# A change to a kernel

A Trainium2 kernel in Tile. Each change is traced through the code before it is run; then its result is given, and at the end why.

## The inputs

From the reference program:

~~~python
D_MODEL = 1024
BATCH = 1
SEQ = 512
DEPTH = 2
HEAD_DIM = 64
N_HEADS = D_MODEL // HEAD_DIM
SB_HEADS = N_HEADS // 2
NSA_HEADS = N_HEADS - SB_HEADS
NSA_KV_GROUPS = 2
FOX_HEADS = N_HEADS
CMP_LEN = 32
CMP_STRIDE = 16
SEL_LEN = 64
SEL_TOP = 16
WINDOW = 512
N_BRANCH = 3
Q_BLOCK = 128
ROPE_THETA = 500000.0
ROT_DIM = HEAD_DIM // 4
D_FF = 256 * ((8 * D_MODEL // 3 + 255) // 256)
CONV_WIDTH = 3
NORM_EPS = 1e-6
N_EVEN = (DEPTH + 1) // 2
N_ODD = DEPTH // 2
SB_W = SB_HEADS * HEAD_DIM
NSA_QW = NSA_HEADS * HEAD_DIM
NSA_KVW = NSA_KV_GROUPS * HEAD_DIM
EVEN_SPLITS = (SB_W, SB_W, SB_W, NSA_QW) + (NSA_KVW,) * 6 + (NSA_HEADS * N_BRANCH,)
EVEN_IN = sum(EVEN_SPLITS)
FOX_W = FOX_HEADS * HEAD_DIM
ODD_SPLITS = (FOX_W, FOX_W, FOX_W, FOX_HEADS)
ODD_IN = sum(ODD_SPLITS)
N_ATT_HEADS = 8
ATT_W = N_ATT_HEADS * HEAD_DIM
N_IDX_HEADS = 4
IDX_DIM = HEAD_DIM
INDEX_TOPK_MAX = 256
D_SSM = D_MODEL
SSM_HEAD_DIM = 64
N_SSM_HEADS = D_SSM // SSM_HEAD_DIM
N_GROUPS = 2
def setup_inputs(seed=0):
    out = dict(first_inputs(seed))
    for name, value in second_inputs(seed + 1).items():
        if name != "x":
            out[name + "_2"] = value
    return out
def setup_inputs(seed=0):
    import zlib
    import numpy as np
    out = dict(_drawn_inputs(seed))
    spreads = {}
    factors = {'attn_norm': 3.016,
     'ev_cmp_pos_k': 8.0,
     'ffn_conv_b': 3.983,
     'final_norm': 2.742,
     'b_ada_2': 2.801,
     'norm_g_2': 3.016,
     'conv_b_2': 8.0,
     'd_skip_2': 3.855,
     'ssm_norm_g_2': 4.88}
    for name, (base, spread) in spreads.items():
        noise = np.random.default_rng([zlib.crc32(name.encode()), seed]).standard_normal(out[name].shape)
        drawn = base * np.exp(spread * noise) if base else spread * noise
        out[name] = jnp.asarray(drawn.astype(out[name].dtype))
    for name, factor in factors.items():
        out[name] = (out[name] * factor).astype(out[name].dtype)
    return out
~~~

## The kernel

This version passes the check below. Parts that the changes do not touch are left out, as marked.

~~~python
from contextlib import ExitStack
import numpy as np
import concourse.bass as bass
import concourse.tile as tile
from concourse import mybir
F32 = mybir.dt.float32
F32R = mybir.dt.float32r
AF = mybir.ActivationFunctionType
OP = mybir.AluOpType
AX = mybir.AxisListType
ADD, SUB, MUL, MAX, MIN = OP.add, OP.subtract, OP.mult, OP.max, OP.min
BIG = 1.0e30
D = 1024
S = 512
# ... lines 15 to 18 left out
def _cols(v):
    return v.reshape(-1, 128).T
# ... lines 21 to 30 left out
def _constants():
# ... lines 32 to 35 left out
    out["ident"] = (p == c).astype(f)
# ... lines 37 to 39 left out
    mk[:, 384:] = np.where(c > p, f(BIG), f(0))
# ... lines 41 to 47 left out
    cm = np.where(16 * np.arange(32)[None, :] + 31 <= t, f(0), f(BIG)).astype(f)
# ... lines 49 to 52 left out
        inv = np.power(f(theta), -(np.arange(half, dtype=f) * f(2.0) / f(rot))).astype(f)
        ang = (pos.astype(f)[:, None] * inv[None, :]).astype(f)
        cs, sn = np.cos(ang).astype(f), np.sin(ang).astype(f)
        return np.concatenate([cs, cs], 1), np.concatenate([-sn, sn], 1)
    a, b = tables(np.arange(512), 500000.0, 16)
    out["ropea"] = np.concatenate([_tokmajor(a), _tokmajor(b)], 2).reshape(128, 128)
    a, b = tables(np.tile(16 * np.arange(32) + 31, 2), 500000.0, 16)
    out["ropec"] = np.concatenate([a, b], 1)
    a, b = tables(np.arange(512), 10000.0, 64)
    out["roped"] = np.concatenate([_tokmajor(a), _tokmajor(b)], 2).reshape(128, 512)
    return out
def _prep(inp):
    i = {k: np.asarray(v) for k, v in inp.items()}
    o = dict(_constants())
    o["xT"] = i["x"][0].T
    small = [("gA", _cols(i["attn_norm"][0])), ("gB", _cols(i["attn_norm"][1])),
             ("gF0", _cols(i["ffn_norm"][0])), ("gF1", _cols(i["ffn_norm"][1])),
             ("fn", _cols(i["final_norm"])), ("fg", _cols(i["final_g_2"])),
             ("gC", _cols(i["norm_g_2"][0])), ("gD", _cols(i["norm_g_2"][1])),
             ("cvec", _cols(i["c_2"][0])),
             ("bada0", _cols(i["b_ada_2"][0])), ("bada1", _cols(i["b_ada_2"][1]))]
# ... lines 74 to 85 stand in the diff
    sq, sk, sv, nq = (w[:, 512 * j:512 * (j + 1)] for j in range(4))
    kc, vc, ksl, vsl, kwn, vwn = (w[:, 2048 + 128 * j:2048 + 128 * (j + 1)] for j in range(6))
    g = w[:, 2816:2840]
    o["a_t"] = _tiles(np.concatenate(
        [np.concatenate([sq[:, 128 * p:128 * p + 128], sk[:, 128 * p:128 * p + 128]], 1) for p in range(4)]
        + [kc, vc], 1))
    groups = [sv[:, :256], sv[:, 256:]]
    for e in range(2):
        c = slice(64 * e, 64 * e + 64)
        groups += [nq[:, 256 * e:256 * e + 256], np.concatenate([ksl[:, c], kwn[:, c], vsl[:, c], vwn[:, c]], 1)]
    o["a_m"] = np.stack([_halves(np.concatenate([m, g[:, 4 * j:4 * j + 4]], 1)) for j, m in enumerate(groups)])
    o["a_pe"] = np.stack([i[n][0].reshape(16, 128).T for n in ("ev_cmp_pos_k", "ev_cmp_pos_v")])
    o["a_cw"] = np.stack([_rows(i[n][0]).reshape(128, 1024) for n in ("ev_cmp_w_k", "ev_cmp_w_v")])
    def out_halves(wo):
        r = _rows(wo).reshape(128, 2, 4, 4, 256)
        return r.transpose(1, 3, 0, 2, 4).reshape(2, 4, 128, 1024)
    o["a_o"] = out_halves(i["ev_w_out"][0])
    w = i["od_w_in"][0]
    q, k, v, f = w[:, :1024], w[:, 1024:2048], w[:, 2048:3072], w[:, 3072:]
    o["b_t"] = _tiles(np.concatenate(
        [np.concatenate([q[:, 128 * p:128 * p + 128], k[:, 128 * p:128 * p + 128]], 1) for p in range(8)], 1))
# ... lines 107 to 109 left out
    for l in range(2):
        w = i["ffn_w_in"][l]
        a, b = _tiles(w[:, :2816]), _tiles(w[:, 2816:])
        o[f"f_i{l}"] = np.stack([a, b], 1)
        w2 = i["ffn_w_out"][l]
        o[f"f_oa{l}"] = np.stack([_tiles(w2[:1024]), _tiles(w2[1024:2048])])
        o[f"f_ob{l}"] = _tiles(w2[2048:])
        w = i["w_in_2"][l]
        offs = np.cumsum([0, 512, 64, 64, 512, 256, 64, 4, 1024, 1536, 16, 1024, 1024])
        q, k, v, ga, qi, ki, wi, z, xbc, dt, gla, gls = (w[:, offs[j]:offs[j + 1]] for j in range(12))
        o[f"c_m0{l}"] = _halves(np.concatenate([qi, wi], 1))
        o[f"c_m1{l}"] = _halves(np.concatenate([ki, k, v, dt], 1))
        o[f"c_mq{l}"] = np.stack([_halves(q[:, :256]), _halves(q[:, 256:])])
        o[f"c_mz{l}"] = np.stack([_halves(z[:, 256 * j:256 * j + 256]) for j in range(4)])
        o[f"c_x{l}"] = _tiles(xbc)
        o[f"c_ga{l}"] = _tiles(ga)
        o[f"c_gla{l}"] = _tiles(gla)
        o[f"c_gls{l}"] = _tiles(gls)
        o[f"c_ba{l}"] = _tiles(i["w_branch_a_2"][l])
        o[f"c_bs{l}"] = out_halves(i["w_branch_s_2"][l])
        o[f"c_o{l}"] = _tiles(i["w_out_2"][l])
        o[f"ada{l}"] = i["w_ada_2"][l].reshape(8, 128, 3, 1024).transpose(0, 2, 1, 3)
    return {k: np.ascontiguousarray(v) for k, v in o.items()}
# ... lines 133 to 139 stand in the diff
class Core:
    def __init__(s, tc, ctx, a):
        s.tc, s.nc, s.a = tc, tc.nc, a
        e = ctx.enter_context
        s.const = e(tc.tile_pool(name="const", bufs=1))
        s.up = e(tc.tile_pool(name="up", bufs=1))
        s.wp = e(tc.tile_pool(name="wp", bufs=1))
        s.np = e(tc.tile_pool(name="np", bufs=1))
        s.dp = e(tc.tile_pool(name="dram", bufs=1, space=bass.MemoryType.DRAM))
        s.ps = e(tc.tile_pool(name="ps", bufs=1, space=bass.MemoryType.PSUM))
        s.consts()
    def pool(s, name, bufs=1, side="left"):
        return s.tc.tile_pool(name=name, bufs=bufs, side=side, reuse_waits="tile")
    def new_x(s):
        s.xes = ExitStack()
        p = s.xes.enter_context(s.pool("x", side="right"))
        s.x = [p.tile([128, S], F32, name=f"x{m}") for m in range(8)]
    def bank(s, tag, bufs=None):
        return s.ps.tile([128, 512], F32, tag=tag, name="ps_" + tag, bufs={"d": 3, "s": 2, "t": 2, "o": 1}[tag])
    def ctile(s, name, shape, dt=F32):
        return s.const.tile(shape, dt, name="c_" + name)
# ... lines 161 to 164 left out
    def consts(s):
# ... lines 166 to 171 left out
        sm = s.load("small", [128, NSMALL])
        s.sm = {n: sm[:, o:o + w] for n, (o, w) in SMALL.items()}
        s.ident = s.load("ident", [128, 128])
# ... lines 175 to 182 left out
        rv = s.a["rowv"]
        n = rv.shape[1]
        s.rowv = s.ctile("rowv", [128, n])
        nc.scalar.dma_start(s.rowv, bass.AP(tensor=rv.tensor, offset=rv.offset, ap=[[0, 128], [1, n]]))
# ... lines 187 to 202 left out
    def spread(s, h, rows):
        r = slice(64 * (h % 2), 64 * (h % 2) + 64)
        return s.oneh[r, h // 2], rows[r, :]
    def piece(s, src, n):
# ... lines 207 to 210 left out
        nc.sync.dma_start(ws[:, :n], src)
        nc.scalar.activation(wh[:, :n], ws[:, :n], AF.Copy)
        nc.vector.tensor_tensor(wl[:, :n], ws[:, :n], wh[:, :n].bitcast(F32), SUB)
# ... lines 214 to 219 left out
    def dense_t(s, src, xs, out=None, nm=1):
        nk = len(xs)
        n = 128 * nm
        wh, wl = s.piece(src, nk * n)
        outs = []
        for j in range(nm):
            o = s.bank("d")
            for q, (xh, xl) in enumerate(xs):
                w = slice(q * n + j * 128, q * n + j * 128 + 128)
                s.mm3(o, wh[:, w], wl[:, w], xh, xl, q == 0, q == nk - 1)
            outs.append(o)
        return outs[0] if nm == 1 else outs
# ... lines 232 to 241 left out
    def split(s, hi, lo, src, scale=None):
        nc = s.nc
        if scale is None:
            nc.scalar.activation(hi, src, AF.Copy)
            nc.vector.tensor_tensor(lo, src, hi.bitcast(F32), SUB)
        else:
            nc.scalar.activation(hi, src, AF.Copy, scale=scale)
            nc.vector.scalar_tensor_tensor(lo, src, scale, hi.bitcast(F32), op0=MUL, op1=SUB)
    def u(s):
        return list(zip(s.uh, s.ul))
    def sumsq(s, np, scale=None, tag="acc"):
        nc = s.nc
        acc = np.tile([128, S], F32, tag=tag, name="acc")
        for m in range(8):
            kw = {} if scale is None else {"scale": scale[:, m:m + 1]}
            if m == 0:
                nc.scalar.activation(acc, s.x[m], AF.Square, **kw)
            else:
                sq = np.tile([128, S], F32, tag="sq", name="sq", bufs=2)
                last = nc.scalar.activation(sq, s.x[m], AF.Square, **kw)
                nc.vector.tensor_tensor(acc, acc, sq, ADD)
# ... lines 263 to 269 left out
    def rsqrt(s, out, ss, n, tp, shape, tag, last=None):
# ... lines 271 to 276 left out
        s.after(pre, nc.scalar.activation(t, ss, AF.Ln, scale=1.0 / n, bias=s.eps[:p]))
        nc.scalar.activation(out, t, AF.Exp, scale=-0.5)
        nc.vector.tensor_tensor(t, out, out, MUL)
        nc.vector.scalar_tensor_tensor(t, ss, n * 1e-6, t, op0=ADD, op1=MUL)
        nc.vector.tensor_scalar(t, t, -0.5 / n, 1.5, op0=MUL, op1=ADD)
        nc.vector.tensor_tensor(out, out, t, MUL)
    def norm_late(s, g, tok=False):
        for m in range(8):
            s.split(s.uh[m], s.ul[m], s.x[m], s.sm[g][:, m:m + 1])
# ... lines 286 to 295 left out
    def norm_mod(s, l, fn):
        nc, mod = s.nc, s.mod[l]
        xs = s.dp.tile([8, 128, S], F32, name=f"xs{l}")
        with s.pool("nt", side="right") as p:
# ... lines 300 to 302 left out
            if fn is None:
                s.rsqrt(r1, s1, D, p, [128, S], "n", last)
                rr = r1
                for m in range(8):
                    nc.scalar.dma_start(xs[m], s.x[m])
            else:
                f = s.sm[fn]
# ... lines 310 to 319 left out
            for m in range(8):
                t = p.tile([128, S], F32, tag="hn", name="hn", bufs=2)
                nc.vector.scalar_tensor_tensor(t, s.x[m], cm[:, m:m + 1], rr, op0=MUL, op1=MUL)
                nc.scalar.activation(s.uh[m], t, AF.Identity, bias=mod[:, m:m + 1])
                nc.vector.scalar_tensor_tensor(s.ul[m], t, mod[:, m:m + 1], s.uh[m].bitcast(F32), op0=ADD, op1=SUB)
            if fn is not None:
                for m in range(8):
                    nc.vector.scalar_tensor_tensor(s.x[m], s.x[m], f[:, m:m + 1], r1, op0=MUL, op1=MUL)
                    nc.scalar.dma_start(xs[m], s.x[m])
        s.xes.close()
        return xs
    def norm_out(s, g):
        with s.pool("nt", side="right") as p:
# ... lines 333 to 335 left out
            for m in range(8):
                s.nc.vector.scalar_tensor_tensor(s.x[m], s.x[m], s.sm[g][:, m:m + 1], rb, op0=MUL, op1=MUL)
                (s.nc.sync, s.nc.scalar)[m % 2].dma_start(s.a["out"][m * 128:(m + 1) * 128, :], s.x[m])
    def add_x(s, m, o):
        s.nc.vector.tensor_tensor(s.x[m], s.x[m], o, ADD)
    def ffn(s, l, filler):
        nc = s.nc
        s.norm_late(f"gF{l}")
        cw = s.sm[f"fcw{l}"].rearrange("p (t w) -> p t w", w=4)
        with s.pool(f"ffn{l}", 2) as wk:
            gt = {}
            u = s.u()
            def pair(p):
                pa = s.dense_t(s.a[f"f_i{l}"][p, 0], u)
                pb = s.dense_t(s.a[f"f_i{l}"][p, 1], u)
                av = wk.tile([128, S], F32, tag="av", name="av")
                bv = wk.tile([128, S], F32, tag="bv", name="bv")
                cv = wk.tile([128, S], F32, tag="cv", name="cv")
                nc.vector.tensor_tensor(av, pa, s.rb, MUL)
                nc.scalar.activation(cv, av, AF.Identity, scale=cw[:, p, 2:3], bias=cw[:, p, 3:4])
                nc.vector.scalar_tensor_tensor(cv[:, 1:], av[:, :511], cw[:, p, 1:2], cv[:, 1:], op0=MUL, op1=ADD)
                nc.vector.scalar_tensor_tensor(cv[:, 2:], av[:, :510], cw[:, p, 0:1], cv[:, 2:], op0=MUL, op1=ADD)
                nc.vector.tensor_tensor(bv, pb, s.rb, MUL)
                nc.scalar.activation(cv, cv, AF.Silu)
                nc.vector.tensor_tensor(bv, bv, cv, MUL)
# ... lines 361 to 366 left out
            def out(grp):
                ks = [gt[p] for p in ((0, 8), (8, 16), (16, 22))[grp] and range(*((0, 8), (8, 16), (16, 22))[grp])]
                for m in range(8):
                    src = s.a[f"f_oa{l}"][grp, m] if grp < 2 else s.a[f"f_ob{l}"][m]
                    s.add_x(m, s.dense_t(src, ks))
# ... lines 372 to 382 left out
    def ada(s, l, pool):
# ... lines 384 to 387 left out
        if l == 0:
            s.csil = s.ctile("csil", [128, 8])
            nc.scalar.activation(s.csil, s.sm["cvec"], AF.Silu)
        acc = pool.tile([128, 3072], F32, name="adacc", tag="adacc")
        for k in range(8):
            for j in range(3):
# ... lines 394 to 398 left out
                else:
                    nc.vector.scalar_tensor_tensor(acc[:, c], ws[:, :1024], s.csil[:, k:k + 1], acc[:, c],
                                                   op0=MUL, op1=ADD)
# ... lines 402 to 405 left out
        nc.vector.tensor_tensor(mod, o[:, :24], s.sm[f"bada{l}"], ADD)
        nc.vector.scalar_tensor_tensor(mod[:, 8:16], mod[:, 8:16], 1.0, s.sm["gCD"[0] + "CD"[l]], op0=ADD, op1=MUL)
# ... lines 408 to 412 left out
    def smax_head(s, q, k, r, mask, V, O, first, last, gate=None, extra=None):
        nc, p = s.nc, s.hp
        mn = p.tile([128, 4], F32, tag="mn", name="mn", bufs=3)
        sm = p.tile([128, 4], F32, tag="smm", name="smm", bufs=3)
        P = []
        for i in range(4):
# ... lines 419 to 425 left out
            nc.vector.tensor_tensor_reduce(pt, b[:, :n], mask(i), 1.0, 3.0e38, ADD, MIN, mn[:, i:i + 1])
            nc.scalar.activation(pt, pt, AF.Exp, scale=-1.0, bias=mn[:, i:i + 1], accum_out=sm[:, i:i + 1])
            P.append(pt)
        rs = p.tile([128, 4], F32, tag="rcp", name="rcp", bufs=3)
        nc.vector.reciprocal(rs, sm)
# ... lines 431 to 434 left out
        for j in range(4):
            w = (4 - j) * 128
            b = s.bank("t")
            for i in range(j, 4):
                nc.tensor.transpose(b[:, (i - j) * 128:(i - j + 1) * 128], P[i][:, j * 128:(j + 1) * 128], s.ident)
# ... lines 440 to 444 left out
    def fold_out(s, O, dst):
# ... lines 446 to 448 left out
        nc.vector.tensor_tensor(dst, O[0:64, :], t, ADD)
    def sb_head(s, q, k, r, V, O):
        nc, p = s.nc, s.hp
        sp, A = {}, {}
        for i in (3, 2, 1, 0):
# ... lines 454 to 459 left out
            nc.scalar.activation(e[:, :w], e[:, :w], AF.Exp, scale=-1.0)
            nc.scalar.activation(e[:, :w], e[:, :w], AF.Ln, bias=s.one)
            nc.vector.scalar_tensor_tensor(e[:, :w], Z[:, :w], 0.0, e[:, :w], op0=MAX, op1=ADD)
            nc.gpsimd.affine_select(out=e[:, :128], in_=e[:, :128], compare_op=OP.is_gt, fill=0.0, base=0,
                                    pattern=[[1, 128]], channel_multiplier=-1)
# ... lines 465 to 467 left out
            sp[i] = (h, l)
            for j in range(3, i - 1, -1):
                T = s.ntri if j == i else s.nones
                o = Z[:, (j - i) * 128:w]
                nc.tensor.matmul(o, T, sp[j][0], start=False, stop=False, skip_group_check=True)
                nc.tensor.matmul(o, T, sp[j][1], start=False, stop=j == i, skip_group_check=True)
            a = s.wt("sba")
            nc.scalar.activation(a[:, :w], Z[:, :w], AF.Exp)
            nc.gpsimd.affine_select(out=a[:, :128], in_=a[:, :128], compare_op=OP.is_gt, fill=0.0, base=0,
                                    pattern=[[1, 128]], channel_multiplier=-1)
# ... lines 478 to 484 left out
    def rope16(s, p, x, nh, tab):
# ... lines 486 to 489 left out
        def tb(o, w):
            return tab[:, o:o + w].rearrange("p (h w) -> p h w", h=1).to_broadcast([n, nh, w])
# ... lines 492 to 494 left out
        nc.vector.tensor_tensor(x[:, :, 0:16], a, b, ADD)
    def vsplit(s, dst, src, scale):
        nh = dst.shape[1]
        s.split(dst[:, :, 0, :], dst[:, :, 1, :], src.rearrange("p (h d) -> p h d", h=nh), scale)
    def out_half(s, src, ks):
        for mp in range(4):
            o = s.dense_t(src[mp], ks, nm=2)
            s.add_x(2 * mp, o[0])
            s.add_x(2 * mp + 1, o[1])
    def layer_a(s):
# ... lines 505 to 508 left out
        with s.pool("la", 1) as p:
# ... lines 510 to 522 left out
            def qk_pair(src, j, sign):
                r = []
                for e, sc in ((0, sign * 0.125), (1, 1.0)):
                    o = s.dense_t(src[2 * j + e], u)
# ... lines 527 to 530 left out
                    r.append((h, l))
# ... lines 532 to 545 left out
            for pr in range(4):
                if pr % 2 == 0:
                    sv_chunk(pr // 2)
                q, k = qk_pair(a["a_t"], pr, 1.0)
                V = sv[pr // 2]
                def mk(b, pr=pr, q=q, k=k, V=V):
                    hh = (2 * pr + b) % 4
                    return lambda O: s.sb_head(q, k, slice(64 * b, 64 * b + 64),
                                               lambda i: V[:, i, hh].rearrange("p a d -> p (a d)"), O)
                ot.append(o_pair(f"sb{pr}", [mk(0), mk(1)]))
# ... lines 556 to 559 left out
            with s.pool("cmp", 1) as cp:
# ... lines 561 to 563 left out
                for e in range(2):
                    cw = cp.tile([128, 16, 64], F32, tag="cw", name="cw")
                    nc.sync.dma_start(cw.rearrange("p a b -> p (a b)"), a["a_cw"][e])
                    o = s.dense_t(a["a_t"][8 + e], u)
# ... lines 568 to 582 left out
                    for g in range(2):
                        nc.scalar.activation(cT[:, g], cs[:, g].to_broadcast([64, 4, 32]), AF.Identity, bias=pc)
                    if e == 0:
# ... lines 586 to 588 left out
                        nc.tensor.transpose(b[:64, :64], k0, s.ident[:64, :64])
# ... lines 590 to 594 left out
                        nc.tensor.transpose(b[:, :64], kt.rearrange("p a d -> p (a d)"), s.ident[:64, :64])
                        s.split(kch, kcl, b[:, :64])
                    else:
                        for g in range(2):
                            b = s.bank("t")
                            nc.tensor.transpose(b[:, :64], cT[:, g].rearrange("p a c -> p (a c)"), s.ident[:64, :64])
# ... lines 601 to 609 left out
            def to_heads(tk, e, scale=None):
                b = s.bank("t")
                for t in range(4):
                    nc.tensor.transpose(b[:, t * 128:(t + 1) * 128],
                                        tk[t][:, 2 * e:2 * e + 2, :].rearrange("p h d -> p (h d)"), s.ident)
                h, l = qk_tile(), qk_tile()
                s.split(h, l, b, scale)
                return h, l
            ot = []
            for g in range(2):
                tq, tkk = [], []
                V = p.tile([128, 4, 2, 2, 64], F32R, tag="V", name="V", bufs=2)
                def ev_q(t, o):
                    x = s.wt("tq", (128, 4, 64))
                    nc.scalar.activation(x, o[:, :256].rearrange("p (h d) -> p h d", h=4), AF.Copy, scale=rt[:, t:t + 1])
                    s.rope16(p, x, 4, s.ropea[:, 32 * t:32 * t + 32])
                    tq.append(x)
                def ev_k(t, o):
                    x = s.wt("tkk", (128, 4, 64))
                    for e in range(2):
                        nc.scalar.activation(x[:, e::2], o[:, :128].rearrange("p (h d) -> p h d", h=2), AF.Copy,
                                             scale=rt[:, t:t + 1])
                    s.rope16(p, x, 4, s.ropea[:, 32 * t:32 * t + 32])
                    tkk.append(x)
                    s.vsplit(V[:, t], o[:, 128:256], rt[:, t:t + 1])
                tok_chunk(2 + 2 * g, ev_q)
                qT = [to_heads(tq, pr, -0.125) for pr in range(2)]
# ... lines 637 to 640 left out
                nc.scalar.activation(gf, gates[:, :, 12 * g:12 * g + 12], AF.Exp, scale=-1.0)
                nc.vector.tensor_scalar(gf, gf, 1.0, None, op0=ADD)
                nc.vector.reciprocal(gf, gf)
                pc = []
                for i in range(4):
# ... lines 646 to 648 left out
                    cmk = s.cmask[:, 32 * i:32 * i + 32].rearrange("p (h c) -> p h c", h=1).to_broadcast([128, 2, 32])
                    for hb in range(2):
# ... lines 651 to 655 left out
                        nc.vector.tensor_tensor(w[:, hb::2], b[:, :64].rearrange("p (h c) -> p h c", h=2), cmk, ADD)
                    m4 = p.tile([128, 4, 1], F32, tag="m4", name="m4", bufs=2)
                    nc.vector.tensor_reduce(m4, w, op=MIN, axis=AX.X)
                    nc.vector.tensor_tensor(w, m4.to_broadcast([128, 4, 32]), w, SUB)
                    nc.scalar.activation(w, w, AF.Exp)
                    nc.vector.tensor_reduce(m4, w, op=ADD, axis=AX.X)
# ... lines 662 to 665 left out
                    nc.vector.tensor_tensor(w, w, m4.to_broadcast([128, 4, 32]), MUL)
                    pc.append(w)
                b = s.bank("t")
                for i in range(4):
                    nc.tensor.transpose(b[:, i * 128:(i + 1) * 128], pc[i].rearrange("p h c -> p (h c)"), s.ident)
                pcT = [s.wt("pcT", dt=F32R) for _ in "hl"]
                s.split(pcT[0], pcT[1], b)
                for pr in range(2):
                    def mk(b, pr=pr):
                        h = 2 * pr + b
                        r = slice(64 * b, 64 * b + 64)
                        c = slice(32 * h, 32 * h + 32)
                        def f(O):
# ... lines 679 to 681 left out
                            for e in range(2):
                                s.smax_head(qT[pr], kT[e], r, lambda i: s.mk[:, 384 - 128 * i:],
# ... lines 684 to 686 left out
                    ot.append(o_pair(f"nsa{g}{pr}", [mk(0), mk(1)]))
            es.close()
            s.out_half(a["a_o"][1], ot)
    def softplus(s, p, out, x, n, neg=False):
# ... lines 691 to 695 left out
        nc.scalar.activation(e, e, AF.Exp, scale=-1.0)
        nc.vector.tensor_scalar(uu, e, 1.0, None, op0=ADD)
        nc.vector.scalar_tensor_tensor(t, uu, -1.0, e, op0=ADD, op1=SUB)
# ... lines 699 to 701 left out
        nc.vector.tensor_tensor(e, e, t, SUB)
        nc.vector.tensor_scalar(t, x, -1.0 if neg else 1.0, 0.0, op0=MUL, op1=MAX)
        nc.vector.tensor_tensor(out, e, t, ADD)
    def bcast_rows(s, p, name, rows):
# ... lines 706 to 708 left out
        for o in (0, 64):
            nc.scalar.activation(c[o:o + 16, :], rows[0:16, :], AF.Copy)
            nc.vector.tensor_tensor(c[o + 32:o + 48, :], rows[0:16, :], c[0:16, :].bitcast(F32), SUB)
        return c
    def layer_b(s):
# ... lines 714 to 717 left out
        with s.pool("lb", 1) as p:
# ... lines 719 to 722 left out
            def v_chunk(j):
                v = p.tile([128, 4, 4, 2, 64], F32R, tag="V", name="V", bufs=2)
                Vs[j] = v
                def ev(t, o):
                    s.vsplit(v[:, t], o[:, :256], rt[:, t:t + 1])
                    if j == 0:
                        nc.vector.scalar_tensor_tensor(fl[:, t], o[:, 256:272], rt[:, t:t + 1], s.rowv[:, 0:16],
                                                       op0=MUL, op1=ADD)
# ... lines 731 to 736 left out
            def qk_pair(j):
                r = []
                for e, sc in ((0, -0.125), (1, 1.0)):
                    o = s.dense_t(a["b_t"][2 * j + e], u)
# ... lines 741 to 744 left out
                    r.append((h, l))
                return r
            ot = []
            for pr in range(8):
                if pr % 2 == 0:
                    v_chunk(pr // 2)
                if pr == 0:
# ... lines 752 to 756 left out
                        nc.tensor.matmul(b[:16, j * 128:], lf[:, 16 * j:16 * j + 16], s.tri[:, :512 - j * 128],
                                         start=j == 0, stop=j == 3)
                    cum = s.bcast_rows(p, "cum", b)
                q, k = qk_pair(pr)
                V = Vs[pr // 2]
                f = s.wt("of")
                for b in range(2):
                    h = 2 * pr + b
                    O = s.bank("o")
                    s.smax_head(q, k, slice(64 * b, 64 * b + 64), lambda i: s.mk[:, 384 - 128 * i:],
                                lambda j: V[:, j, h % 4].rearrange("p a d -> p (a d)"), O, True, True,
                                extra=s.spread(h, cum))
                    s.fold_out(O, f[64 * b:64 * b + 64, :])
                hh = p.tile([128, S], F32R, tag="oth", name="oth", bufs=5)
                ll = p.tile([128, S], F32R, tag="otl", name="otl", bufs=5)
                s.split(hh, ll, f)
                ot.append((hh, ll))
                if pr % 4 == 3:
                    s.out_half(a["b_o"][pr // 4], ot[-4:])
    def layer_c(s, l, fn=None):
        nc, a = s.nc, s.a
# ... lines 778 to 785 stand in the diff
            hw = p.tile([128, 12, 5], F32, name="hw")
            nc.vector.tensor_scalar(hw, scw, 0.5, None, op0=MUL)
            def rope(dst, src, nh, t):
                cs = s.roped[:, 128 * t:128 * t + 128]
                x = src.rearrange("p (h d) -> p h d", h=nh)
                b = p.tile([128, 4, 64], F32, tag="rp", name="rp", bufs=2)[:, :nh]
                def tb(o, w):
                    return cs[:, o:o + w].rearrange("p (h w) -> p h w", h=1).to_broadcast([128, nh, w])
                nc.vector.tensor_tensor(dst, x, tb(0, 64), MUL)
                nc.vector.tensor_tensor(b[:, :, 0:32], x[:, :, 32:64], tb(64, 32), MUL)
                nc.vector.tensor_tensor(b[:, :, 32:64], x[:, :, 0:32], tb(96, 32), MUL)
                nc.vector.tensor_tensor(dst, dst, b, ADD)
            qtok = [p.tile([128, 8, 64], F32, name=f"qtok{t}") for t in range(4)]
            kT = [p.tile([128, S], F32R, name=f"kT{e}") for e in "hl"]
            V = p.tile([128, 4, 2, 64], F32R, name="Vd")
            sel = {i: p.tile([128, (i + 1) * 128], F32, name=f"sel{i}") for i in (1, 2, 3)}
            dtr = p.tile([128, 4, 16], F32, name="dtr")
            ms = [p.tile([128, S], F32, name=f"ms{m}") for m in range(8)]
            with s.pool(f"ix{l}", 1) as ip:
                kitok, qitok = [], []
                wis = ip.tile([128, 4, 4], F32, name="wis")
                def ev1(t, o):
# ... lines 808 to 812 left out
                    kitok.append(x2)
                    s.split(V[:, t, 0], V[:, t, 1], o[:, 128:192])
                    nc.vector.tensor_tensor(dtr[:, t], o[:, 192:208], dtb, ADD)
                s.dense_m(a[f"c_m1{l}"], 208, ev1)
                kiT = [ip.tile([128, S], F32R, name=f"kiT{e}") for e in "hl"]
                for e, dst in ((0, kiT), (1, kT)):
                    b = s.bank("t")
                    for t in range(4):
                        nc.tensor.transpose(b[:, t * 128:(t + 1) * 128],
                                            kitok[t][:, e].rearrange("p h d -> p (h d)"), s.ident)
                    s.split(dst[0], dst[1], b)
                def ev0(t, o):
                    x = ip.tile([128, 4, 64], F32, name=f"qi{t}")
                    rope(x, o[:, 0:256], 4, t)
                    qitok.append(x)
# ... lines 828 to 830 left out
                for pr in range(2):
                    b = s.bank("t")
                    for t in range(4):
                        nc.tensor.transpose(b[:, t * 128:(t + 1) * 128],
                                            qitok[t][:, 2 * pr:2 * pr + 2, :].rearrange("p h d -> p (h d)"), s.ident)
                    h = ip.tile([128, S], F32R, name=f"qih{pr}")
                    lo = ip.tile([128, S], F32R, name=f"qil{pr}")
                    s.split(h, lo, b, 0.125)
                    qiT.append((h, lo))
                for i in (1, 2, 3):
                    n = (i + 1) * 128
                    sc = sel[i]
                    for h in range(4):
# ... lines 844 to 851 left out
                        else:
                            rl = ip.tile([128, S], F32, tag="rl", name="rl", bufs=2)
                            nc.scalar.activation(rl[:, :n], b[:, :n], AF.Relu)
                            nc.vector.scalar_tensor_tensor(sc, rl[:, :n], w, sc, op0=MUL, op1=ADD)
                    nc.gpsimd.affine_select(out=sc[:, n - 128:], in_=sc[:, n - 128:], compare_op=OP.is_ge, fill=-BIG,
                                            base=0, pattern=[[-1, 128]], channel_multiplier=1)
            SENT = -3.0e38
            def topk():
                for i in (1, 2, 3):
                    for _ in range(16):
                        m8 = p.tile([128, 8], F32, tag="m8", name="m8", bufs=2)
                        nc.vector.max(m8, sel[i])
                        nc.vector.match_replace(sel[i], m8, sel[i], SENT)
                        yield
                    nc.vector.tensor_scalar(sel[i], sel[i], SENT, BIG, op0=OP.not_equal, op1=MUL)
            tk = topk()
            def step(n=1):
                for _ in range(n):
                    next(tk, None)
            dt = p.tile([128, 64], F32, name="dt")
            s.softplus(p, dt, dtr.rearrange("p t h -> p (t h)"), 64)
            na = p.tile([128, 16], F32, name="na")
            nc.scalar.activation(na, alog, AF.Exp)
            adt = p.tile([128, 4, 16], F32, name="adt")
            nc.vector.scalar_tensor_tensor(adt, dt.rearrange("p (t h) -> p t h", h=16), -1.0,
                                           na.rearrange("p (t h) -> p t h", t=1).to_broadcast([128, 4, 16]),
                                           op0=MUL, op1=MUL)
            adf = adt.rearrange("p t h -> p (t h)")
            b = s.bank("t")
            nc.tensor.matmul(b[:, 0:64], s.tri[:, 0:128], adf, start=True, stop=True)
# ... lines 882 to 887 stand in the diff
            nc.vector.tensor_tensor(dst_, b[:, 64:128], acs, SUB)
            nc.scalar.activation(dst_, dst_, AF.Exp)
            cd = p.tile([128, 64], F32, name="cd")
            nc.scalar.activation(cd, b[:, 64:128], AF.Exp)
            b = s.bank("t")
            for c in range(4):
                nc.tensor.transpose(b[:16, c * 128:(c + 1) * 128], acs[:, 16 * c:16 * c + 16], s.ident)
            acr = s.bcast_rows(p, "acr", b)
            def q_chunk(j):
                def ev(t, o):
                    rope(qtok[t][:, 4 * j:4 * j + 4, :], o[:, 0:256], 4, t)
                s.dense_m(a[f"c_mq{l}"][j], 256, ev)
            def bc(v, c, h0, nh, w):
# ... lines 901 to 909 stand in the diff
                    return s.mk[:, 384:] if i == 0 else sel[i]
                def gate_s(m):
                    o = s.dense_t(a[f"c_gls{l}"][m], u)
# ... lines 913 to 927 stand in the diff
                            O = s.bank("o")
                            s.smax_head((qh, ql), kT, slice(64 * hb, 64 * hb + 64), smask,
                                        lambda j: V[:, j].rearrange("p a d -> p (a d)"), O, True, True)
                            s.fold_out(O, f[64 * hb:64 * hb + 64, :])
                        o = s.dense_t(a[f"c_ga{l}"][pr], u)
                        th = s.wt("gth")
                        nc.scalar.activation(th, o, AF.Tanh, scale=0.5)
                        nc.vector.scalar_tensor_tensor(th, th, 1.0, o, op0=ADD, op1=MUL)
                        nc.vector.scalar_tensor_tensor(f, f, 0.5, th, op0=MUL, op1=MUL)
                        h = op.tile([128, S], F32R, name=f"oah{pr}")
# ... lines 938 to 949 stand in the diff
                    for m in range(8):
                        o = s.dense_t(a[f"c_ba{l}"][m], oa)
                        th = sg[m]
                        nc.vector.scalar_tensor_tensor(th, th, 1.0, o, op0=ADD, op1=MUL)
                        nc.vector.tensor_tensor(th, ms[m], th, ADD)
                        h = ap.tile([128, S], F32R, name=f"mgh{m}")
                        lo = ap.tile([128, S], F32R, name=f"mgl{m}")
                        s.split(h, lo, th, 0.5)
                        mg.append((h, lo))
                    for m in range(8):
# ... lines 960 to 966 stand in the diff
        nc.scalar.dma_start(gsb, bass.AP(tensor=gr.tensor, offset=gr.offset + l * D + g * S, ap=[[0, 128], [1, S]]))
        def conv_to(j, dst):
            o = s.dense_t(a[f"c_x{l}"][j], u)
            cv = sp.tile([128, S], F32, tag="cv", name="cv", bufs=3)
            th = sp.tile([128, S], F32, tag="cv", name="th", bufs=3)
            nc.scalar.activation(cv, o, AF.Identity, scale=hw[:, j, 3:4], bias=hw[:, j, 4:5])
            for d in (1, 2, 3):
                nc.vector.scalar_tensor_tensor(cv[:, d:], o[:, :S - d], hw[:, j, 3 - d:4 - d], cv[:, d:],
# ... lines 975 to 992 stand in the diff
        nc.scalar.activation(Bt.rearrange("p c n -> p (c n)"), b, AF.Copy)
# ... lines 994 to 1022 stand in the diff
                nc.vector.scalar_tensor_tensor(z[t], th, 1.0, o[:, :256], op0=ADD, op1=MUL)
            s.dense_m(a[f"c_mz{l}"][2 * g + hf], 256, ev)
            prev = None
            for c in range(4):
                t = slice(c * 128, c * 128 + 128)
                b = s.bank("t")
                for j in range(2):
                    nc.tensor.transpose(b[:, j * 128:(j + 1) * 128], xs[j][:, t], s.ident)
                b3 = b[:, :256].rearrange("p (h d) -> p h d", h=4)
# ... lines 1032 to 1050 stand in the diff
                    s3 = st[:, :256].rearrange("p (h d) -> p h d", h=4)
                    nx = sp.tile([128, 4, 64], F32, tag="prev", name="prev", bufs=2)
                    if c == 0:
                        nc.scalar.activation(nx, s3, AF.Copy)
                    else:
                        nc.vector.tensor_tensor(nx, prev, bc(cd, c, h0, 4, 64), MUL)
# ... lines 1057 to 1066 stand in the diff
        s.rsqrt(r1, s1, 512, sp, [128, 4], "y", last)
        for c in range(4):
            yf = Y[c].rearrange("p h d -> p (h d)")
            nc.vector.scalar_tensor_tensor(yf, yf, r1[:, c:c + 1], gsb, op0=MUL, op1=MUL)
            b = s.bank("t")
            for j in range(4):
                nc.tensor.transpose(b[:, j * 128:(j + 1) * 128], yf[:, j * 128:(j + 1) * 128], s.ident)
            t = slice(c * 128, c * 128 + 128)
            s.split(yT[0][:, :, t], yT[1][:, :, t], b.rearrange("p (j t) -> p j t", j=4))
        ys = [(yT[0][:, j], yT[1][:, j]) for j in range(4)]
        for mp in range(4):
            o = s.dense_t(a[f"c_bs{l}"][g, mp], ys, nm=2)
            for e in range(2):
                m = 2 * mp + e
                if g == 0:
                    nc.scalar.activation(ms[m], o[e], AF.Copy)
                else:
                    nc.vector.tensor_tensor(ms[m], ms[m], o[e], ADD)
    def store(s):
        for m in range(8):
            s.nc.sync.dma_start(s.a["out"][m * 128:(m + 1) * 128, :], s.x[m])
PARTS = ("A", "F0", "B", "F1", "C", "D", "N2")
def _body(tc, a, parts=PARTS):
    with ExitStack() as ctx:
        s = Core(tc, ctx, a)
        for part in parts:
# ... lines 1093 to 1102 left out
            else:
                l = "CD".index(part)
                if l not in getattr(s, "mod", {}):
                    with s.pool(f"ada{l}") as p:
                        if l:
                            s.csil = s.ctile("csil", [128, 8])
                            s.nc.scalar.activation(s.csil, s.sm["cvec"], AF.Silu)
# ... lines 1110 to 1128 left out
~~~

## The check

Each version is built for the chip and then run in the instruction-level simulator with its race detector on. The run must end, and the outputs must be finite and agree with the reference within bounds. A version can fail by a data race, a semaphore race, a deadlock, NaN or inf, wrong values, a read of memory that it has not written, or a refusal by the build. The simulator fills memory that was never written with NaN and refuses most reads of bytes that still belong to an earlier tile. Tile gives a tile its slot at its first write; tiles of one tag take their slots in the order in which the code first writes them, while other ready work may be reordered; a deadlock over slots is found when the kernel is built. The race detector takes semaphore waits and drains, with what follows from them, as order. Queue order serves between TensorE's matmuls and transposes, except in the row-tile case below; on another engine it does not order a compute instruction's write after an earlier compute instruction's read, whatever the distance. It also counts as data races, when nothing orders them, two engines on one PSUM bank and 32-partition quadrant, reads included; two matmuls from different row tiles of one tiling mode into one bank and quadrant; and two Pool instructions in which different Q7 cores both read or both write the same 16 partitions, the cores being counted from each operand's start partition. A wait on an engine's compute instruction covers its earlier compute instructions. Most reads of SBUF or PSUM bytes last written under another tensor's name are refused, padding included.

## Change 1, to the kernel above

~~~diff
--- before.py
+++ after.py
@@ -74,12 +74,13 @@
     for l in range(2):
         w = np.concatenate([i["ffn_conv_w"][l], i["ffn_conv_b"][l][None]], 0)
         small.append((f"fcw{l}", w.reshape(4, 22, 128).transpose(2, 1, 0).reshape(128, 88)))
+        small.append((f"dsk{l}", _cols(np.repeat(i["d_skip_2"][l], 64))))
         w = np.concatenate([i["conv_w_2"][l], i["conv_b_2"][l][None]], 0)
         small.append((f"scw{l}", w.reshape(5, 12, 128).transpose(2, 1, 0).reshape(128, 60)))
     o["small"] = np.concatenate([a for _, a in small], 1)
     rows = [("bf", i["od_b_f"][0])]
     for l in range(2):
-        rows += [(f"dtb{l}", i["dt_bias_2"][l]), (f"alog{l}", i["a_log_2"][l]), (f"dsk{l}", i["d_skip_2"][l])]
+        rows += [(f"dtb{l}", i["dt_bias_2"][l]), (f"alog{l}", i["a_log_2"][l])]
     o["rowv"] = np.concatenate([a for _, a in rows])[None]
     o["ssmg"] = i["ssm_norm_g_2"]
     w = i["ev_w_in"][0]
@@ -133,7 +134,7 @@
 SMALL = {}
 _off = 0
 for _n, _w in ([("gA", 8), ("gB", 8), ("gF0", 8), ("gF1", 8), ("fn", 8), ("fg", 8), ("gC", 8), ("gD", 8),
-                ("cvec", 8), ("bada0", 24), ("bada1", 24), ("fcw0", 88), ("scw0", 60), ("fcw1", 88), ("scw1", 60)]):
+                ("cvec", 8), ("bada0", 24), ("bada1", 24), ("fcw0", 88), ("dsk0", 8), ("scw0", 60), ("fcw1", 88), ("dsk1", 8), ("scw1", 60)]):
     SMALL[_n] = (_off, _w)
     _off += _w
 NSMALL = _off
@@ -778,8 +779,8 @@
         mod = s.mod[l]
         xsave = s.norm_mod(l, fn)
         u = s.u()
-        o0 = 16 + 48 * l
-        dtb, alog, dsk = (s.rowv[:, o0 + 16 * j:o0 + 16 * j + 16] for j in range(3))
+        o0 = 16 + 32 * l
+        dtb, alog = (s.rowv[:, o0 + 16 * j:o0 + 16 * j + 16] for j in range(2))
         scw = s.sm[f"scw{l}"].rearrange("p (t w) -> p t w", w=5)
         with s.pool(f"lc{l}", 1) as p:
             s.load_onehot(p)
@@ -882,6 +883,8 @@
             nc.tensor.matmul(b[:, 64:128], s.ones, adf, start=True, stop=True)
             acs = p.tile([128, 64], F32, name="acs")
             nc.vector.tensor_copy(acs, b[:, 0:64])
+            nacs = p.tile([128, 64], F32, name="nacs")
+            nc.vector.tensor_scalar(nacs, b[:, 0:64], -1.0, None, op0=MUL)
             eac = p.tile([128, 64], F32, name="eac")
             nc.scalar.activation(eac, acs, AF.Exp)
             dst_ = p.tile([128, 64], F32, name="dst")
@@ -901,9 +904,16 @@
                 return v[:, 16 * c + h0:16 * c + h0 + nh].rearrange("p (h w) -> p h w", w=1).to_broadcast([128, nh, w])
             with s.pool(f"sd{l}", 1) as sp:
                 gr = a["ssmg"]
+                identr = sp.tile([128, 128], F32R, name="identr")
+                nc.vector.tensor_copy(identr, s.ident)
+                later = sp.tile([128, S], F32R, name="later")
+                t = sp.tile([128, S], F32, tag="cv", name="lt", bufs=3)
+                nc.vector.memset(t, 0.0)
+                nc.gpsimd.affine_select(out=t, in_=t, compare_op=OP.is_ge, fill=-BIG, base=0,
+                                        pattern=[[0, 4], [1, 128]], channel_multiplier=-1)
+                nc.vector.tensor_copy(later, t)
                 for g in range(2):
-                    s.ssd_group(l, g, p, sp, hw, dt, acs, eac, dst_, cd, acr, dsk, gr, step, q_chunk, ms, bc)
-            step(1000)
+                    s.ssd_group(l, g, p, sp, hw, dt, nacs, eac, dst_, cd, acr, identr, later, gr, step, q_chunk, ms, bc)
             with s.pool(f"oa{l}", 1) as op:
                 oa, sg = [], []
                 def smask(i):
@@ -913,15 +923,24 @@
                     th = s.wt("gth")
                     nc.scalar.activation(th, o, AF.Tanh, scale=0.5)
                     nc.vector.scalar_tensor_tensor(ms[m], th, 1.0, ms[m], op0=ADD, op1=MUL)
+                def gate_a(m):
+                    o = s.dense_t(a[f"c_gla{l}"][m], u)
+                    th = op.tile([128, S], F32, name=f"sg{m}")
+                    nc.scalar.activation(th, o, AF.Tanh, scale=0.5)
+                    sg.append(th)
                 with s.pool(f"at{l}", 1) as ap:
                     s.heads_pool(ap, of=2, gth=2, fold=1, p=2, pth=2, ptl=2)
+                    for m in range(8):
+                        gate_s(m)
+                        step(6)
+                    step(1000)
                     for pr in range(4):
                         b = s.bank("t")
                         for t in range(4):
                             nc.tensor.transpose(b[:, t * 128:(t + 1) * 128],
                                                 qtok[t][:, 2 * pr:2 * pr + 2, :].rearrange("p h d -> p (h d)"), s.ident)
-                        qh = ap.tile([128, S], F32R, tag="qh", name="qh", bufs=1)
-                        ql = ap.tile([128, S], F32R, tag="ql", name="ql", bufs=1)
+                        qh = ap.tile([128, S], F32R, tag="qh", name="qh", bufs=2)
+                        ql = ap.tile([128, S], F32R, tag="ql", name="ql", bufs=2)
                         s.split(qh, ql, b, -0.125)
                         f = s.wt("of")
                         for hb in range(2):
@@ -938,12 +957,8 @@
                         lo = op.tile([128, S], F32R, name=f"oal{pr}")
                         s.split(h, lo, f)
                         oa.append((h, lo))
-                        for m in (2 * pr, 2 * pr + 1):
-                            gate_s(m)
-                            o = s.dense_t(a[f"c_gla{l}"][m], u)
-                            th = op.tile([128, S], F32, name=f"sg{m}")
-                            nc.scalar.activation(th, o, AF.Tanh, scale=0.5)
-                            sg.append(th)
+                        gate_a(2 * pr)
+                        gate_a(2 * pr + 1)
                 s.new_x()
                 with s.pool(f"mg{l}", 1) as ap:
                     mg = []
@@ -960,7 +975,7 @@
                         nc.scalar.dma_start(s.x[m], xsave[m])
                         o = s.dense_t(a[f"c_o{l}"][m], mg)
                         nc.vector.scalar_tensor_tensor(s.x[m], o, mod[:, 16 + m:17 + m], s.x[m], op0=MUL, op1=ADD)
-    def ssd_group(s, l, g, p, sp, hw, dt, acs, eac, dst_, cd, acr, dsk, gr, step, q_chunk, ms, bc):
+    def ssd_group(s, l, g, p, sp, hw, dt, nacs, eac, dst_, cd, acr, identr, later, gr, step, q_chunk, ms, bc):
         nc, a = s.nc, s.a
         u = s.u()
         gsb = sp.tile([128, S], F32, tag="gsb", name="gsb")
@@ -975,18 +990,17 @@
                                                op0=MUL, op1=ADD)
             nc.scalar.activation(th, cv, AF.Tanh)
             nc.vector.scalar_tensor_tensor(dst, th, 1.0, cv, op0=ADD, op1=MUL)
-            step()
-        BT = sp.tile([128, S], F32, tag="BT", name="BT")
-        CT = sp.tile([128, S], F32, tag="CT", name="CT")
+        BT = sp.tile([128, S], F32, tag="BT", name="BT", bufs=2)
+        CT = sp.tile([128, S], F32, tag="CT", name="CT", bufs=2)
         conv_to(8 + g, BT)
         conv_to(10 + g, CT)
         cbp = s.bank("t")
         for c in range(4):
             t = slice(c * 128, c * 128 + 128)
             nc.tensor.matmul(cbp[:, t], BT[:, t], CT[:, t], start=True, stop=True)
-        cb = sp.tile([128, 4, 128], F32, tag="cb", name="cb")
+        cb = sp.tile([128, 4, 128], F32, tag="cb", name="cb", bufs=2)
         nc.scalar.activation(cb.rearrange("p c n -> p (c n)"), cbp, AF.Copy)
-        Bt = sp.tile([128, 4, 128], F32, tag="Bt", name="Bt")
+        Bt = sp.tile([128, 4, 128], F32, tag="Bt", name="Bt", bufs=2)
         b = s.bank("t")
         for c in range(4):
             nc.tensor.transpose(b[:, c * 128:(c + 1) * 128], BT[:, c * 128:(c + 1) * 128], s.ident)
@@ -994,29 +1008,31 @@
         yT = [sp.tile([128, 4, S], F32R, tag=f"yT{e}", name="yT") for e in "hl"]
         Y = [sp.tile([128, 8, 64], F32, tag=f"Y{c}", name="Y") for c in range(4)]
         ysum = sp.tile([128, 4, 2], F32, tag="ysum", name="ysum")
+        dd = sp.tile([128, 4, 128], F32, tag="dd", name="dd")
+        for j in range(4):
+            dc = s.sm[f"dsk{l}"][:, 4 * g + j:4 * g + j + 1]
+            nc.vector.tensor_scalar(dd[:, j], s.ident, dc, None, op0=MUL)
         for hf in range(2):
             h0 = 8 * g + 4 * hf
             M = []
             for h in range(4):
                 b = s.bank("s")
-                nc.tensor.matmul(b, *s.spread(h0 + h, acr), start=True, stop=True)
-                m = sp.tile([128, 4, 128], F32, tag="M", name="M", bufs=4)
-                col = acs.rearrange("p (c h) -> p c h", h=16)[:, :, h0 + h:h0 + h + 1].to_broadcast([128, 4, 128])
-                nc.vector.tensor_tensor(m, b.rearrange("p (c l) -> p c l", c=4), col, SUB)
-                nc.gpsimd.affine_select(out=m, in_=m, compare_op=OP.is_ge, fill=-BIG, base=0,
-                                        pattern=[[0, 4], [1, 128]], channel_multiplier=-1)
-                nc.scalar.activation(m, m, AF.Exp)
+                nc.tensor.matmul(b, *s.spread(h0 + h, acr), start=True, stop=False)
+                nc.tensor.matmul(b, identr, later, start=False, stop=True)
+                m = sp.tile([128, 4, 128], F32, tag="M", name="M", bufs=5)
+                for c in range(4):
+                    nc.scalar.activation(m[:, c], b[:, c * 128:c * 128 + 128], AF.Exp,
+                                         bias=nacs[:, 16 * c + h0 + h:16 * c + h0 + h + 1])
                 nc.vector.tensor_tensor(m, m, cb, MUL)
                 M.append(m)
-                step()
             xs = []
             for j in range(2):
-                t = sp.tile([128, S], F32, tag=f"xs{j}", name="xs")
+                t = sp.tile([128, S], F32, tag=f"xs{j}", name="xs", bufs=2)
                 conv_to(4 * g + 2 * hf + j, t)
                 xs.append(t)
             if g == 0:
                 q_chunk(hf)
-            z = [sp.tile([128, 256], F32, tag=f"z{t}", name="z") for t in range(4)]
+            z = [sp.tile([128, 256], F32, tag=f"z{t}", name="z", bufs=1) for t in range(4)]
             def ev(t, o):
                 th = sp.tile([128, 256], F32, tag="ysq", name="zt", bufs=1)
                 nc.scalar.activation(th, o[:, :256], AF.Tanh, scale=0.5)
@@ -1032,19 +1048,20 @@
                 xd = sp.tile([128, 4, 64], F32, tag="xd", name="xd", bufs=2)
                 nc.vector.tensor_tensor(xd, b3, bc(dt, c, h0, 4, 64), MUL)
                 y = Y[c][:, 4 * hf:4 * hf + 4]
-                nc.vector.tensor_tensor(y, b3, bc(dsk, 0, h0, 4, 64), MUL)
                 yd = s.bank("s")
-                for h in range(4):
-                    nc.tensor.matmul(yd[:, 64 * h:64 * h + 64], M[h][:, c], xd[:, h], start=True, stop=True)
-                nc.vector.tensor_tensor(y, y, yd[:, :256].rearrange("p (h d) -> p h d", h=4), ADD)
+                for j in range(2):
+                    nc.tensor.matmul(yd[:, j * 128:(j + 1) * 128], xs[j][:, t], dd[:, 2 * hf + j], start=True, stop=False)
+                    for h in (2 * j, 2 * j + 1):
+                        nc.tensor.matmul(yd[:, 64 * h:64 * h + 64], M[h][:, c], xd[:, h], start=False, stop=h % 2 == 1)
+                yd3 = yd[:, :256].rearrange("p (h d) -> p h d", h=4)
                 if c:
                     yo = s.bank("s")
                     nc.tensor.matmul(yo[:, :256], CT[:, t], prev.rearrange("p h d -> p (h d)"), start=True, stop=True)
-                    w = sp.tile([128, 4, 64], F32, tag="w", name="w", bufs=2)
+                    w = sp.tile([128, 4, 64], F32, tag="w", name="w", bufs=3)
                     nc.vector.tensor_tensor(w, yo[:, :256].rearrange("p (h d) -> p h d", h=4), bc(eac, c, h0, 4, 64), MUL)
-                    nc.vector.tensor_tensor(y, y, w, ADD)
+                    nc.vector.tensor_tensor(w, w, yd3, ADD)
                 if c < 3:
-                    xdd = sp.tile([128, 4, 64], F32, tag="w", name="xdd", bufs=2)
+                    xdd = sp.tile([128, 4, 64], F32, tag="w", name="xdd", bufs=3)
                     nc.vector.tensor_tensor(xdd, xd, bc(dst_, c, h0, 4, 64), MUL)
                     st = s.bank("s")
                     nc.tensor.matmul(st[:, :256], Bt[:, c], xdd.rearrange("p h d -> p (h d)"), start=True, stop=True)
@@ -1057,10 +1074,10 @@
                         nc.vector.tensor_tensor(nx, nx, s3, ADD)
                     prev = nx
                 yf = y.rearrange("p h d -> p (h d)")
-                nc.vector.scalar_tensor_tensor(yf, yf, 0.5, z[c], op0=MUL, op1=MUL)
+                src = w.rearrange("p h d -> p (h d)") if c else yd[:, :256]
+                nc.vector.scalar_tensor_tensor(yf, src, 0.5, z[c], op0=MUL, op1=MUL)
                 sq = sp.tile([128, 256], F32, tag="ysq", name="ysq", bufs=1)
                 last = nc.scalar.activation(sq, yf, AF.Square, accum_out=ysum[:, c, hf:hf + 1])
-                step()
         s1 = sp.tile([128, 4], F32, tag="s1", name="s1")
         r1 = sp.tile([128, 4], F32, tag="r1", name="r1")
         nc.vector.tensor_tensor(s1, ysum[:, :, 0], ysum[:, :, 1], ADD)
~~~

### Trace

1. The diff, hunk by hunk.
- `_prep`, `SMALL`: `dsk{l}` moves from `rowv` to `small` as 8 columns.
- `layer_c` head: `o0 = 16 + 32 * l`.
- New `nacs` [128,64], read from PSUM `b` (tag t).
- Pool `sd`: new `identr`, `later` (F32R), `lt` (tag cv); `step(1000)` moves out.
- `gate_a` split off; `gate_s` and top-k run before the heads; `qh`, `ql` get 2 slots.
- `ssd_group`: `step()` calls removed; BT, CT, cb, Bt, xs0, xs1 get 2 slots, M 5, w 3; new `dd`.
- Decay mask by a second matmul into bank s, Exp with bias.
- Skip term by matmul into `yd`; `y` written once from `w` or `yd`.

2. Layouts. `small` order per layer is fcw, dsk, scw in both `_prep` and `SMALL`. `np.repeat(d_skip, 64)` has 1024 values; column m, partition p holds channel 128m+p. `xs[j]` is conv tile `4*g+2*hf+j`; `dd[:, 2*hf+j]` uses column `4*g + 2*hf+j`. For g=1, hf=1, j=1 both give 7. `rowv` is 16+32+32 = 80 wide; l=1 reads dtb at 48:64, alog at 64:80. The indices agree.

3. `nacs`. VectorE reads `b[:, 0:64]`, and ScalarE later reads `b[:, 64:128]` for `cd`, same bank. Both are accesses of one Tile tensor, and Tile serialises two engines on one bank of a tensor. One PSUM input, fp32 output: legal.

4. Mask values. The old code kept l−p ≥ 0 in each chunk and filled −BIG. `later` holds 0 there and −1e30 elsewhere; `identr.T @ later` equals `later`. The first matmul (`start=True`) writes all 128×512 elements, so the second adds. Then exp(b + mask − acs[p, 16c+h]); column `16*c + h0 + h` matches the old `col`. Masked entries give exp(−1e30) = 0, and 0·(−1e30) is finite. `later` is copied from `lt` before the cv slots recycle.

5. Do those two matmuls collide as different row tiles? `spread` gives 64 partitions starting at 0 or 64; `identr` spans 128. The sizes differ, so they are not two row tiles of one tiling mode, and TensorE queue order serves. Consecutive heads take separate s tiles.

6. `yd` groups in one bank. Order: skip j=0 (`start=True`, columns 0:128), M0, M1 add; then skip j=1 (`start=True`, 128:256), M2, M3 add. The Trainium skill, "PSUM — Partial Sum Buffer", states that a first matmul clears the bits of the whole bank but not the data, and that matmuls complete in program order. The second clear comes after `stop=h % 2 == 1` of h=1, and nothing adds to 0:128 later. The tile framework may reorder ready work, but all six matmuls write one tile in one bank and the column ranges of each group overlap its own start. Could skip j=1 be issued before M0? It is ready earlier, since M0 needs `xd`. If hoisted, bits of 0:128 are cleared and M0 overwrites the skip term. The bank-level tracking of a tensor gives two TensorE instructions queue order, which keeps the written order. The suspicion closes on that tracking, with some doubt left. The product is xs[ch,t]·dsk[ch] laid out [t, ch], equal to the old `b3 * dsk`.

7. Slots of tag s (2 banks), c=0. `yd0` takes slot A and now lives until the final `scalar_tensor_tensor(yf, src, ...)`. `st0` takes slot B; it needs `xdd` and is released by the copy into `nx`. `yf` needs only `yd0` and `z[0]`. No wait on a third slot.

8. c=1. `yd1` waits for A, freed by `yf0`, or B, freed by the copy to `nx`, whichever comes free first. `yo1` waits for the other one, and it reads `prev`, so it also waits for the copy to `nx`. `w = yo*eac` frees the slot of `yo1`; `w += yd3` frees that of `yd1`. `st1` takes one of them; it needs `xdd1`, which depends on `xd` only. c=2 repeats this. c=3 has `yd3`, `yo3` and no `st`. Each release needs only tiles written earlier, so no cycle forms.

9. Tag w (3 slots). Sequence xdd0, w1, xdd1, w2, xdd2, w3. `w1` now lives to `yf1`, while `xdd1` is written: two live. `w2` can take xdd0's slot, freed by `st0`. `xdd2` can take w1's, freed by `yf1`, or xdd1's, freed by `st1`. Enough. At c=0 `w` is unbound but `if c` guards it. `y` is fully written by `yf` for each hf. Tag M has four live of five slots.

10. Top-k. The generator yields 3×16 = 48 times; 8×`step(6)` consumes 48, and `step(1000)` runs the last `tensor_scalar` on `sel[3]` before any `smask`. `gate_s(m)` follows both `ssd_group` calls, so `ms[m]` is complete; `gth` tiles are released by their own consumer. `sg` is appended in order 0..7.

11. SBUF growth in `sd`, per partition: identr 512, later 2048, dd 2048, BT, CT, cb, Bt, xs0, xs1 at 2048 each = 12288, M 2048, w 1024: 19,968 B. Printed tiles of old `sd` in KiB: gsb 2, cv 6, BT/CT/cb/Bt 8, yT 16, Y 8, M 8, xs 4, z 4, ysq 1, xd 2, w 2, prev 2 = 63; new 82.5.

12. Compare with other phases under the same `lc` pool (which gains 256 B). Old attention phase: `oa` 16 + sg 16 = 32, `at` with of 4, gth 4, fold 2, pth 4, ptl 4, qh/ql 4, and P tiles up to about 10: about 64; new 68. Merge phase: oa 32 + mg 32 + x 16 = 80. So the passing kernel held 80 KiB beside `lc`, and `sd` now asks 82.5. Printed `lc` tiles: qtok 8, kT 4, V 2, sel 4.5, ms 16, rp 2, acr 2, small tiles about 3: about 42, plus one-hot and softplus tiles. The sizes of const, up, wp, np and the one-hot tile stand in lines left out, so the total cannot be formed. The new peak is about 2.75 KiB over a peak that passed; an overflow is possible, not shown.

13. Legality. F32R tiles are written by VectorE in the existing `split` as the low part, and here as matmul operands both F32R. Pool runs one new `affine_select` on full partitions after a VectorE memset, ordered by Tile; the per-head Pool instructions are gone, with no explicit waits attached.

14. Weighing. No certain fault is found. The first risk is a build refusal for SBUF, as the peak rises slightly above the old one. The riskiest new access is the second `start=True` into `yd`, closed by its place after the h=1 matmul with `stop=h % 2 == 1`. The version is expected to pass.

Verdict before the run: it passes the check (chance of passing: 62 in 100).

### Result

The version passed the check.

## Why change 1 passed

A near version produced NaN or inf:

~~~text
NonfiniteError: dt.float32@ps_s_12975_set:[[512, 128], [1, 128]]_acted has 3846 nonfinite elements, 23.47412109375%
~~~

From that version to this one (the hunks that bear on the fault; 3 others are left out):

~~~diff
--- before.py
+++ after.py
@@ -905,6 +905,14 @@
             with s.pool(f"sd{l}", 1) as sp:
                 gr = a["ssmg"]
+                identr = sp.tile([128, 128], F32R, name="identr")
+                nc.vector.tensor_copy(identr, s.ident)
+                later = sp.tile([128, S], F32R, name="later")
+                t = sp.tile([128, S], F32, tag="cv", name="lt", bufs=3)
+                nc.vector.memset(t, 0.0)
+                nc.gpsimd.affine_select(out=t, in_=t, compare_op=OP.is_ge, fill=-BIG, base=0,
+                                        pattern=[[0, 4], [1, 128]], channel_multiplier=-1)
+                nc.vector.tensor_copy(later, t)
                 for g in range(2):
-                    s.ssd_group(l, g, p, sp, hw, dt, nacs, eac, dst_, cd, acr, gr, step, q_chunk, ms, bc)
+                    s.ssd_group(l, g, p, sp, hw, dt, nacs, eac, dst_, cd, acr, identr, later, gr, step, q_chunk, ms, bc)
             with s.pool(f"oa{l}", 1) as op:
                 oa, sg = [], []
@@ -1010,21 +1018,20 @@
             for h in range(4):
                 b = s.bank("s")
-                nc.tensor.matmul(b, *s.spread(h0 + h, acr), start=True, stop=True)
-                m = sp.tile([128, 4, 128], F32, tag="M", name="M", bufs=4)
+                nc.tensor.matmul(b, *s.spread(h0 + h, acr), start=True, stop=False)
+                nc.tensor.matmul(b, identr, later, start=False, stop=True)
+                m = sp.tile([128, 4, 128], F32, tag="M", name="M", bufs=5)
                 for c in range(4):
                     nc.scalar.activation(m[:, c], b[:, c * 128:c * 128 + 128], AF.Exp,
                                          bias=nacs[:, 16 * c + h0 + h:16 * c + h0 + h + 1])
-                nc.gpsimd.affine_select(out=m, in_=m, compare_op=OP.is_ge, fill=0.0, base=0,
-                                        pattern=[[0, 4], [1, 128]], channel_multiplier=-1)
                 nc.vector.tensor_tensor(m, m, cb, MUL)
                 M.append(m)
             xs = []
             for j in range(2):
-                t = sp.tile([128, S], F32, tag=f"xs{j}", name="xs")
+                t = sp.tile([128, S], F32, tag=f"xs{j}", name="xs", bufs=2)
                 conv_to(4 * g + 2 * hf + j, t)
                 xs.append(t)
             if g == 0:
                 q_chunk(hf)
-            z = [sp.tile([128, 256], F32, tag=f"z{t}", name="z") for t in range(4)]
+            z = [sp.tile([128, 256], F32, tag=f"z{t}", name="z", bufs=1) for t in range(4)]
             def ev(t, o):
                 th = sp.tile([128, 256], F32, tag="ysq", name="zt", bufs=1)
@@ -1045,6 +1052,6 @@
                 for j in range(2):
                     nc.tensor.matmul(yd[:, j * 128:(j + 1) * 128], xs[j][:, t], dd[:, 2 * hf + j], start=True, stop=False)
-                for h in range(4):
-                    nc.tensor.matmul(yd[:, 64 * h:64 * h + 64], M[h][:, c], xd[:, h], start=False, stop=True)
+                    for h in (2 * j, 2 * j + 1):
+                        nc.tensor.matmul(yd[:, 64 * h:64 * h + 64], M[h][:, c], xd[:, h], start=False, stop=h % 2 == 1)
                 yd3 = yd[:, :256].rearrange("p (h d) -> p h d", h=4)
                 if c:
~~~

The weak spot is the decay `Exp` over bank s. Its argument at row p, column l of a chunk is acs[l] − acs[p]. By the code, `adt` is −dt·exp(alog), so its running sum `acs` falls along the chunk. The argument is positive for l < p and can overflow fp32.

The near version ran `Exp` on the unmasked bank and applied `affine_select(... fill=0.0 ...)` afterwards. The message names a `ps_s` slice `[[512, 128], [1, 128]]` marked `_acted`, likely this activation. Its 3846 of 16384 elements are 23.47%, which fits within the 8128 entries with l < p. The message shows that the simulator refuses the nonfinite values before the mask removes them. What a chip does there: not run.

This version adds −BIG first, through `nc.tensor.matmul(b, identr, later, start=False, stop=True)`, so those entries become 0. The kernel before the change also filled −BIG ahead of `Exp`.

The second risk is `yd`. The near version issued both `start=True` matmuls before any `M[h]` matmul. The Trainium skill, "PSUM — Partial Sum Buffer", states that the second start clears the bank's written bits, so `M[0]` and `M[1]` would overwrite the skip term (not run). Nesting `for h in (2 * j, 2 * j + 1)` finishes columns 0:128 first.

The trace in hindsight. Step 4 decided it: "Masked entries give exp(−1e30) = 0". It did not name the overflow that this prevents. Step 6 closed the `yd` risk by the right line.

Step 8 is false in "depends on `xd` only": `xdd` also reads `dst_`, written before the loop, so no cycle follows. Step 1 lists `step(1000)` as moving out of pool `sd`, but by its indent it already stood after that block; it moves into pool `at`. Step 9's "At c=0 `w` is unbound" holds only for `hf` = 0; at `hf` = 1 the name still holds an earlier tile, and `if c` guards both cases. The sums 19,968 B, 63, 82.5 and 80 recount correctly.

Step 12 rested on left-out shapes. Step 6's hoisting doubt rested on a guess about the builder's bank tracking. The pass shows that SBUF fits and that, in this simulated build, the matmul order held and steps 3 and 5 raised no race.

To carry over. When a causal decay mask is moved around an `Exp`, check the sign of the argument in the masked half and, where it is positive and can overflow, confirm that −BIG is added or filled in before the activation. When two accumulation groups share a PSUM bank and quadrant and both use `start=True`, check that the first group's last add precedes the second start.
